# A change to a kernel

A Trainium2 kernel in raw Bass. Each change is traced through the code before it is run; then its result is given, and at the end why.

## The inputs

From the reference program:

~~~python
D_MODEL = 1024
BATCH = 1
SEQ = 256
DEPTH = 2
GRID_W = 64
CTX_LEN = 256
N_MIXERS = 2
N_MOD = 9
D_FF = 2816
GMLP_D_FF = 6 * D_MODEL
GMLP_HALF = GMLP_D_FF // 2
CHUNK = 128
GMLP_GROUPS = 8
HEAD_DIM = 128
N_HEADS = D_MODEL // HEAD_DIM
N_KV_HEADS = 2
Q_DIM = N_HEADS * HEAD_DIM
KV_DIM = N_KV_HEADS * HEAD_DIM
ROPE_THETA = 10000.0
Q_BLOCK = 128
LN_EPS = 1e-5
RMS_EPS = 1e-6
ALPHA = (2.0 * DEPTH) ** 0.25
BETA = (8.0 * DEPTH) ** -0.25
N_A = (DEPTH + 1) // 2
N_B = DEPTH // 2
EPS = 1e-6
NEG_INF = -1e30
HEAD_DIM_2 = 64
ATT_HEADS = 8
ATT_WIDTH = ATT_HEADS * HEAD_DIM_2
MOBA_BLOCK = 256
MOBA_TOPK = 3
MOBA_Q_CHUNK = 32
CONV_WIDTH = 256
CONV_GROUPS = 4
CONV_KERNEL = 31
GLA_HEADS = 4
GLA_DK = 64
GLA_DV = 64
GLA_KWIDTH = GLA_HEADS * GLA_DK
GLA_VWIDTH = GLA_HEADS * GLA_DV
GLA_GATE_RANK = 16
GLA_TAU = 16.0
GLA_CHUNK = 64
MIX_WIDTH = ATT_WIDTH + CONV_WIDTH + GLA_VWIDTH
FFN_RES = 0.5
_drawn_inputs = setup_inputs
def setup_inputs(seed=0):
    out = dict(first_inputs(seed))
    for name, value in second_inputs(seed + 1).items():
        if name != "x":
            out[name + "_2"] = value
    return out
def setup_inputs(seed=0):
    import zlib
    import numpy as np
    out = dict(_drawn_inputs(seed))
    spreads = {}
    factors = {'ctx': 4.063,
     'b_mod': 3.234,
     'gmlp_ln_g': 8.0,
     'gmlp_ln_b': 8.0,
     'gmlp_b_s': 8.0,
     'attn_q_norm': 8.0,
     'attn_k_norm': 8.0,
     'ffn1_norm_2': 5.497,
     'mix_norm_2': 3.299,
     'q_norm_2': 8.0,
     'k_norm_2': 8.0,
     'conv_b_2': 8.0,
     'conv_norm_g_2': 19.009,
     'conv_norm_b_2': 49.742,
     'gla_gate_b_2': 7.935,
     'gla_out_norm_2': 7.383,
     'ffn2_norm_2': 5.323}
    for name, (base, spread) in spreads.items():
        noise = np.random.default_rng([zlib.crc32(name.encode()), seed]).standard_normal(out[name].shape)
        drawn = base * np.exp(spread * noise) if base else spread * noise
        out[name] = __import__('jax').numpy.asarray(drawn.astype(out[name].dtype))
    for name, factor in factors.items():
        out[name] = (out[name] * factor).astype(out[name].dtype)
    return out
~~~

## The kernel

This version passes the check below. Parts that the changes do not touch are left out, as marked.

~~~python
from contextlib import ExitStack
import numpy as np
import concourse.bass as bass
from concourse import mybir
P = 128
B2 = 6
F32 = mybir.dt.float32
F32R = mybir.dt.float32r
I32 = mybir.dt.int32
ALU = mybir.AluOpType
ACT = mybir.ActivationFunctionType
AX = mybir.AxisListType
D = 1024
KD = D // P
T = 256
# ... lines 16 to 24 left out
HEADS, KV_HEADS, HD = 8, 2, 128
QKV = (HEADS + 2 * KV_HEADS) * HD
M_HEADS, M_HD = 8, 64
G_HEADS, G_D = 4, 64
# ... lines 29 to 37 left out
CW = 256
def plan():
    subs = []
    for l in range(DEPTH):
# ... lines 42 to 44 left out
        subs.append(dict(block=1, layer=l, kind="ffn", part=0, streams=both, post=both))
        subs.append(dict(block=1, layer=l, kind=mixer, part=1, streams=both, post=(0,) if last else both))
        subs.append(dict(block=1, layer=l, kind="ffn", part=2, streams=(0,) if last else both,
                         post=(0,) if last else both))
    for l in range(DEPTH):
        for part, kind in enumerate(("ffn", "mix", "ffn")):
            subs.append(dict(block=2, layer=l, kind=kind, part=part, streams=(0,), post=(0,)))
    n = dict(unit=FIRST, inq=FIRST, h=FIRST, sg=0, group=0, pre=0, tr=0, item=0, mix=0)
    for i, s in enumerate(subs):
# ... lines 54 to 81 left out
    return subs
class Items(list):
    def __init__(self, block):
        self.d, self.masked = (HD, False) if block == 1 else (M_HD, True)
        n = HEADS if block == 1 else M_HEADS
        super().__init__((h, t, (t + 1) * P if self.masked else 2 * T) for h in range(n) for t in range(TT))
        self.scale = self.d ** -0.5
class Stages:
    def __init__(self, sem, names):
        self.sem, self.names, self.at = sem, names.split(), 0
# ... lines 92 to 94 left out
    def skip(self, name):
        assert self.names[self.at] == name, (name, self.names[self.at])
        self.at = (self.at + 1) % len(self.names)
    def wait(self, eng, name, turn):
        eng.wait_ge(self.sem, turn * len(self.names) + self.names.index(name) + 1)
class Steps:
    def __init__(self, eng, sem, start=0):
        self.eng, self.sem, self.n, self.loop = eng, sem, start, None
    def value(self, n=None):
        n = self.n if n is None else n
        return n if self.loop is None else n + self.loop[0] * self.loop[1]
# ... lines 106 to 113 left out
    def enter(self, i, each):
        self.loop = (i, each)
        self.first = self.n
    def leave(self, times):
        i, each = self.loop
        assert self.n - self.first == each, (self.n - self.first, each)
        self.n, self.loop = self.first + each * times, None
def program(nc, ins, out, subs):
    u_end = subs[-1]["n_unit"] + dict(ffn=33, gmlp=72, attn=12, mix=16)[subs[-1]["kind"]]
    with ExitStack() as ctx:
        def sb(name, shape, dt=F32):
            return ctx.enter_context(nc.sbuf_tensor(name, shape, dt))
        def sem(name):
            return ctx.enter_context(nc.semaphore(name))
        x = sb("x", [P, 2, TT, D])
# ... lines 129 to 131 left out
        mraw = sb("mraw", [P, 2, 2, D])
        acc = sb("acc", [P, 2, D])
        biasrow = sb("biasrow", [P, D])
        gate = sb("gate", [P, 2, D])
        lnp = sb("lnp", [P, 2, D])
        modc = sb("modc", [P, 2, 3, 2, KD])
        prea = sb("prea", [P, 2, KD])
        gaincol = sb("gaincol", [P, KD])
        cvec = sb("cvec", [P, 3, KD])
        svec = sb("svec", [P, 3, KD])
        sg = sb("sg", [P, 2, 512])
        ht = sb("ht", [P, 2, 512])
        ident = sb("ident", [P, P])
        ones = sb("ones", [P, P])
# ... lines 146 to 159 left out
        cgh_, cgl_ = sb("cgh", [P, KD * 16], F32R), sb("cgl", [P, KD * 16], F32R)
        cgh, cgl = cgh_[:], cgl_[:]
        def alias(*shapes):
            with ExitStack() as a:
                return [a.enter_context(nc.sbuf_tensor(n, s, d)) for n, s, d in shapes]
        xh, xl = alias(("xh", [P, KD, 2 * T], F32R), ("xl", [P, KD, 2 * T], F32R))
        qt_t, kt_t, qeo, sc_t, kvs, sts, cg_t = alias(
            ("qt_t", [64, G_HEADS, T], F32), ("kt_t", [64, G_HEADS, T], F32), ("qeo", [64, 2, G_HEADS, T], F32),
            ("sc_t", [P, TT * G_HEADS, P], F32), ("kvs", [64, G_HEADS, 4, G_D], F32),
            ("sts", [64, G_HEADS, 3, G_D], F32), ("cg_t", [32, T], F32))
        q2, k2, tm2, ch_t, cacc, ctok, cw_t = alias(
            ("q2", [64, M_HEADS, T], F32), ("k2", [64, M_HEADS, T], F32), ("tm2", [P, 2, 1024], F32),
            ("ch_t", [P, 2, T + 32], F32), ("cacc", [P, 2, T], F32), ("ctok", [P, TT, 256], F32),
# ... lines 173 to 178 stand in the diff
                                     ("v1", [P, GM_HALF], F32), ("gb", [P, 2, GM_GROUP], F32))
        v = (v0, v1)
        ql, kvc, _, qt1, kt1, tm1 = alias(("ql", [P, TT, QKV], F32), ("kvc", [P, TT, 2 * KV_HEADS * HD], F32),
                                        ("at_z", [P, TT, D], F32), ("qt1", [P, HEADS, T], F32),
                                        ("kt1", [P, KV_HEADS, 2 * T], F32), ("tm1", [P, 2, 1280], F32))
        proj, om, gg, e1, e2, e3, kt, ke = alias(
            ("proj", [P, TT, 3072], F32), ("om", [P, TT, D], F32), ("gg", [P, TT, 256], F32),
            ("e1", [P, TT, 256], F32), ("e2", [P, TT, 256], F32), ("e3", [P, TT, 256], F32),
            ("kt", [P, TT, 256], F32), ("ke", [P, 2, TT, 256], F32))
        bsrow = mraw[0:1, 0, 0]
        ps = ctx.enter_context(nc.psum_tensor("ps", [P, 8, 512], F32))
# ... lines 190 to 197 left out
        hst = place[:, 1808:1856].rearrange("p (a b) -> p a b", a=8)
        hmv = place[:, 1856:1872].rearrange("p (a b) -> p a b", a=8)
        hrs = place[:, 1872:1880]
        tm_ang = place[:, 1880:1944].rearrange("p (t f) -> p t f", t=TT)
        ang = place[:, 384:512].rearrange("p (a t f) -> p a t f", a=2, t=TT)
        wraw_full = [sem("wraw_full0"), sem("wraw_full1")]
        whi_done, wlo_done = sem("whi_done"), sem("wlo_done")
# ... lines 205 to 210 stand in the diff
        pair_free = sem("pair_free")
        sg_ready, h_ready = sem("sg_ready"), sem("h_ready")
        y_evac = sem("y_evac")
        x_ready, z_ready = sem("x_ready"), sem("z_ready")
        tr_done = sem("tr_done")
        tr_act, tr_dve = sem("tr_act"), sem("tr_dve")
        x_mod = sem("x_mod")
# ... lines 218 to 221 left out
        in_full, ident_ready, svec_ready = sem("in_full"), sem("ident_ready"), sem("svec_ready")
# ... lines 223 to 239 left out
        block = ctx.enter_context(nc.Block())
        def mod_of(s):
            w, b = ("w_mod", "b_mod") if s["block"] == 1 else ("ada_w_2", "ada_b_2")
            return ins[w][s["layer"]].rearrange("(p j) n -> p j n", j=KD), ins[b], 3 * D * s["part"]
        def conds(s):
            return (0, 1)[:len(s["streams"])]
        def ffn_w(s):
            l = s["layer"]
            if s["block"] == 1:
# ... lines 249 to 260 left out
        def after(s):
            return subs[s["i"] + 1] if s["i"] + 1 < len(subs) else None
        def loop(eng, n, per, body, steps=None, each=0):
            turns = n // per
            if turns > 1:
                with eng.Fori(0, turns) as i:
                    if steps:
                        steps.enter(i, each)
                    for j in range(per):
                        body(i * per + j, j, i)
                if steps:
                    steps.leave(turns)
            else:
                for j in range(turns * per):
                    body(j, j, 0)
            for j in range(n - turns * per):
                body(turns * per + j, j, turns)
        def split_steps(n, u0, per):
            return (n - per, per) if u0 + n == u_end else (n, 0)
        @block.sync
        def _(sp):
            unit = [FIRST]
            def load_mod(s, sec, q, mu):
                w, b, off = mod_of(s)
                if q == 0:
                    sp.wait_ge(bias_used, sec + (3 * s["i"] + 1))
                    sp.dma_start(biasrow[0:1, :], b[s["layer"]:s["layer"] + 1, bass.ds(sec * D + off, D)])\
                        .then_inc(bias_full, 16)
                sp.wait_ge(mod_used, mu)
                sp.dma_start(mraw[:, q % 2], w[:, 2 * q:2 * q + 2, bass.ds(sec * D + off, D)])\
                    .then_inc(mraw_full[q % 2], 16)
            def load(u, count, halves, by_column=False):
                slot = u % 2
                sp.wait_ge(wlo_done, count)
                for half, a in enumerate(halves):
                    n_a, n_b = a.shape[1], a.shape[2]
                    if by_column:
                        dst = wraw[:, slot].rearrange("p (a t b) -> p a t b", t=2, b=n_b)[:, :, half]
                    else:
                        dst = wraw[:, slot, half * n_a * n_b:(half + 1) * n_a * n_b]\
                            .rearrange("p (a b) -> p a b", a=n_a)
                    sp.dma_start(dst, a).then_inc(wraw_full[slot], 16)
            def phase(n, per, src, mods=None, by_column=False):
                u0 = unit[0]
                def body(idx, j, i):
                    load(u0 + j, idx + u0, src(idx), by_column)
                    if mods is not None:
                        for sec, q in mods_loaded(per, j, i):
                            load_mod(mods, sec, q, sec * 4 + (12 * mods["i"] + q + 1))
                loop(sp, n, per, body)
# ... lines 311 to 316 stand in the diff
                sp.dma_start(cvec[:, k], v.rearrange("(p j) -> p j", j=KD)).then_inc(in_full, 16)
            sp.dma_start(x[:, 0], ins["x"][0].rearrange("(t p) d -> p t d", p=P)).then_inc(in_full, 16)
# ... lines 319 to 325 stand in the diff
                    w_in, w_out = ffn_w(s)
                    w_in = w_in.rearrange("(k p) (t m c) -> p k t m c", p=P, t=2, c=P)
                    w_out = w_out.rearrange("(m p) n -> p m n", p=P)
                    m0 = 0
                    for g, n in enumerate(GROUPS):
                        phase(n, 2 if g else 4, lambda idx: [
                            w_in[:, :, t, bass.ds(idx + m0, 1), :].rearrange("p k m c -> p k (m c)")
                            for t in range(2)], None if g else nxt, by_column=True)
                        phase(n // 2, 2, lambda idx: [w_out[:, bass.ds(idx * 2 + (m0 + kk), 1), :] for kk in range(2)])
                        m0 += n
                elif s["kind"] == "gmlp":
# ... lines 337 to 339 left out
                    for k, c in enumerate(s["streams"]):
                        phase(12, 4, lambda idx: [w_in[:, kk:kk + 4, bass.ds(idx * CW + GM_HALF, CW)]
                                                  for kk in (0, 4)], nxt if k == 0 else None)
                        if k == 0:
                            sp.wait_ge(mod_used, 12 * (s["i"] + 2) + 2)
                            sp.dma_start(bsrow, ins["gmlp_b_s"].rearrange("a g p -> a (g p)")).then_inc(bs_full, 16)
                        u0 = unit[0]
                        def group(idx, j, i):
                            sp.wait_ge(gb_used, idx + (GM_STEPS * k + 1))
                            for b, a in enumerate((lng, lnb)):
                                row = a[bass.ds(idx * GM_GROUP, GM_GROUP)].partition_broadcast(P)
                                sp.dma_start(gb[:, b], row).then_inc(gb_full, 16)
# ... lines 352 to 357 left out
                        loop(sp, GM_STEPS, 1, group)
                        unit[0] += 6 * GM_STEPS
                    sp.wait_ge(w_used, unit[0])
                elif s["kind"] == "attn":
                    for g, name in enumerate(("attn_q_norm", "attn_k_norm")):
                        sp.dma_start(hgain[:, g], ins[name][0].partition_broadcast(P)).then_inc(att_full, 16)
                    for t in range(TT):
                        sp.dma_start(rope[:, t], ins["rope_1"].rearrange("a (t p) d -> p t a d", p=P)[:, t])\
# ... lines 366 to 371 left out
                elif s["kind"] == "mix":
                    w_in = ins["mix_w_in_2"][s["layer"]].rearrange("(k p) n -> p k n", p=P)
                    w_out = ins["mix_w_out_2"][s["layer"]].rearrange("(m p) n -> p m n", p=P)
                    phase(12, 4, lambda idx: [w_in[:, kk:kk + 4, bass.ds(idx * CW, CW)] for kk in (0, 4)], nxt)
                    phase(4, 2, lambda idx: [w_out[:, bass.ds(idx * 2 + kk, 1), :] for kk in range(2)])
            sp.wait_ge(x_ready, subs[-1]["n_pre"] + len(subs[-1]["streams"]) + 1)
            sp.dma_start(out[0].rearrange("(t p) d -> p t d", p=P), x[:, 0]).then_inc(out_full, 16)
            sp.wait_ge(out_full, 16)
        @block.gpsimd
        def _(pool):
            steps = Steps(pool, pstep)
            steps.link(pool.memset(ident[:], 0.0))
            steps.link(pool.affine_select(out=ident[:], in_=ident[:], compare_op=ALU.not_equal, fill=1.0, base=0,
                                          pattern=[[-1, P]], channel_multiplier=1))
            pool.memset(ones[:], 1.0).then_inc(ident_ready, 1)
# ... lines 387 to 397 left out
            def split_h(n, q0, h0, width, at):
                def body(idx, j, i):
                    pool.wait_ge(pair_free, idx + (q0 + 2))
                    split(bass.ds(idx * width + at, width), (q0 + j) % 2, width)
                loop(pool, n, 2, body, steps, 2)
            for s in subs:
                if s["block"] == 2:
                    pool.wait_ge(gain_used, s["i"] - B2)
                    g = ins[{0: "ffn1_norm_2", 1: "mix_norm_2", 2: "ffn2_norm_2"}[s["part"]]][s["layer"]]
# ... lines 407 to 409 left out
                else:
                    pool.wait_ge(ln_used, s["i"])
                    for k, name in enumerate(("ln_g", "ln_b")):
                        pool.dma_start(lnp[:, k], ins[name][s["layer"], s["part"]].partition_broadcast(P))\
# ... lines 414 to 420 left out
                elif s["kind"] == "gmlp":
                    for k, c in enumerate(s["streams"]):
                        u0, q0 = s["n_unit"] + 36 * k + 12, s["n_inq"] + 24 * k + 12
                        power()
                        def group(idx, j, i):
                            pool.wait_ge(w_used, idx * 6 + u0)
                            for q in range(3):
                                pool.wait_ge(pair_free, idx * 3 + (q0 + q + 2))
                                pool.tensor_tensor(scrap[:], mhalf[:, 0:TT], mhalf[:, 0:TT], ALU.add)
                                split(slice(q * 512, (q + 1) * 512), q % 2, 512)
                        loop(pool, GM_STEPS, 1, group, steps, 3)
                elif s["kind"] == "attn":
                    power(nrm[:].rearrange("p a b -> p (a b)"), TT * 16)
                elif s["kind"] == "mix":
                    turn, l = s["n_mix"], s["layer"]
                    pool.wait_ge(x_ready, s["n_pre"] + 1)
                    loads = [(cg_raw.rearrange("p (k c) -> p k c", k=KD),
# ... lines 438 to 440 left out
                             (out_norm, ins["gla_out_norm_2"][l].partition_broadcast(P)),
                             (hgain[:, 0, 0:M_HD], ins["q_norm_2"][l].partition_broadcast(P)),
                             (hgain[:, 1, 0:M_HD], ins["k_norm_2"][l].partition_broadcast(P)),
                             (conv_norm[:, 0], ins["conv_norm_g_2"][l].partition_broadcast(P)),
                             (conv_norm[:, 1], ins["conv_norm_b_2"][l].partition_broadcast(P))]
                    if turn == 0:
                        loads += [(pos[:], ins["positions_2"][0].rearrange("(t p) -> p t", p=P)),
                                  (freqs, ins["rope_freqs_2"][0].partition_broadcast(P))]
                    with nc.allow_non_contiguous_dma("small tables"):
                        for to, a in loads:
                            pool.dma_start(to, a).then_inc(mix_full, 16)
# ... lines 452 to 468 left out
                if s["block"] == 1:
                    for c in s["post"]:
                        power()
        @block.scalar
        def _(act):
# ... lines 474 to 479 left out
            def phase(n, u0, per, evac=None):
# ... lines 481 to 485 left out
                if u0 + n == u_end:
                    loop(act, n - 1, per, body)
                    body(n - 1, (n - 1) % per, 0, False)
                else:
                    loop(act, n, per, body)
            act.wait_ge(in_full, 5 * 16)
            act.activation(svec[:], cvec[:], ACT.Silu).then_inc(svec_ready, 1)
            act.sem_inc(whi_done, FIRST)
            act.wait_ge(wraw_full[0], 16 * FIRST + 32)
            act.activation(wh[:, 0], wraw[:, 0], ACT.Copy).then_inc(whi_done, 1)
            def prepare_half(s, k, c, source=None):
# ... lines 497 to 499 left out
                for kc in range(4):
                    last = act.activation(ptmp[:, c, kc], ps[:, kc // 2, (kc % 2) * T:(kc % 2 + 1) * T], ACT.Identity,
                                          bias=modc[:, s["i"] % 2, 0, c, kc:kc + 1], scale=prea[:, c, kc:kc + 1])
                last.then_inc(tr_act, 1)
                split_input(r, c)
            def split_input(r, c):
                for half, ready in enumerate((tr_act, tr_dve)):
                    act.wait_ge(ready, r + 1)
                    act.activation(xh[:, 4 * half:4 * half + 4, c * T:(c + 1) * T], ptmp[:, c, 4 * half:4 * half + 4],
                                   ACT.Copy).then_inc(pre_hi, 1)
            def copies(u0, q0, to):
                def evac(idx, j, i):
                    pair = (q0 + j) % 2
                    act.wait_ge(w_used, idx + (u0 + 1))
                    act.activation(to[:, :, bass.ds(idx * CW, CW)], ps[:, 2 * pair:2 * pair + 2, 0:CW], ACT.Copy)\
# ... lines 515 to 528 left out
            for s in subs:
                if s["block"] == 2:
# ... lines 531 to 550 left out
                elif s["kind"] == "gmlp":
                    for k, c in enumerate(s["streams"]):
# ... lines 553 to 572 left out
                        loop(act, GM_STEPS, 1, group)
# ... lines 574 to 584 left out
                elif s["kind"] == "mix":
# ... lines 586 to 598 left out
                    stage("softplus", act.activation(e1[:], e1[:], ACT.Ln, bias=ones[:, 0:1]))
# ... lines 600 to 616 left out
                    copy_output(s["n_tr"] + 1)
                    phase(4, u0 + 12, 2)
        @block.vector
        def _(dve):
            steps = Steps(dve, vstep)
            dve.memset(st[:], 0.0).then_inc(gb_used, 1)
            dve.sem_inc(wlo_done, FIRST + 1)
# ... lines 624 to 632 stand in the diff
                dve.wait_ge(mraw_full[q % 2], sec * 32 + 16 * (n // 2 + q // 2 + 1))
                if q == 0:
                    dve.wait_ge(bias_full, sec * 16 + 16 * (3 * s["i"] + 1))
                else:
                    dve.wait_ge(mod_used, sec * 4 + (n + q + 2))
                for jj in range(2):
                    for c in cs:
                        v = 2 if s["block"] == 2 else c
                        op = dve.scalar_tensor_tensor(out=acc[:, c], in0=mraw[:, q % 2, jj],
                                                      scalar=svec[:, v, 2 * q + jj:2 * q + jj + 1],
                                                      in1=biasrow[:] if q == jj == 0 else acc[:, c],
                                                      op0=ALU.mult, op1=ALU.add)
                    if jj == 1:
                        op.then_inc(mod_used, 1)
                    elif q == 0:
                        op.then_inc(bias_used, 1)
                        dve.wait_ge(bias_used, sec + (3 * s["i"] + 2))
                    else:
                        steps.link(op)
            def mod_end(s, sec):
                dve.wait_ge(cols_ready, sec + (3 * s["i"] + 1))
                nc_ = len(conds(s))
                dst = modc[:, s["i"] % 2, bass.ds(sec, 1), 0:nc_, :].rearrange("p a c k -> p (a c k)")
                dve.tensor_copy(dst, ps[:, 4, 0:nc_ * KD]).then_inc(mcol_done, 1)
# ... lines 657 to 661 left out
            def phase(n, u0, per, evac=None, mods=None, marks=0):
                def body(idx, j, i, split=True):
                    if split:
                        split_next(u0 + idx) if isinstance(idx, int) else split_next(u0 + j, i, per)
                    if mods is not None:
                        for sec, q in mods_taken(per, j, i):
                            mod_unit(mods, sec, q)
                    if evac:
                        evac(idx, j, i)
                    if mods is not None and section_done(per, j, i) is not None:
                        mod_end(mods, section_done(per, j, i))
                each = marks + (3 if mods is not None else 0)
                if u0 + n == u_end:
                    loop(dve, n - 1, per, body, steps, each)
                    body(n - 1, (n - 1) % per, 0, False)
                else:
                    loop(dve, n, per, body, steps, each)
            def factors(s):
                b, nc_ = s["i"] % 2, len(conds(s))
                dve.wait_ge(mcol_done, 3 * s["i"] + 3)
                if s["block"] == 1:
                    op = dve.tensor_scalar(prea[:, 0:nc_], modc[:, b, 1, 0:nc_], 1.0, None, ALU.add)
                else:
                    dve.wait_ge(gain_full, 16 * (s["i"] - B2 + 1))
                    op = dve.scalar_tensor_tensor(out=prea[:, 0], in0=modc[:, b, 1, 0], scalar=1.0, in1=gaincol[:],
                                                  op0=ALU.add, op1=ALU.mult)
                op.then_inc(x_mod, 1)
                dve.wait_ge(x_mod, s["i"] + 1)
                if s["block"] == 2:
                    dve.sem_inc(gain_used, 1)
            def split_input(r, c):
                for half in range(2):
                    dve.wait_ge(pre_hi, 2 * r + 1 + half)
                    at = slice(4 * half, 4 * half + 4)
                    dve.tensor_tensor(xl[:, at, c * T:(c + 1) * T], ptmp[:, c, at],
                                      xh[:, at, c * T:(c + 1) * T].bitcast(F32), ALU.subtract).then_inc(pre_ready, 1)
            def prepare_half(s, k, c):
                r = s["n_tr"] + k
                dve.wait_ge(tr_done, r + 1)
                for kc in range(4, 8):
                    last = dve.tensor_scalar(ptmp[:, c, kc], ps[:, kc // 2, (kc % 2) * T:(kc % 2 + 1) * T],
                                             prea[:, c, kc:kc + 1], modc[:, s["i"] % 2, 0, c, kc:kc + 1],
                                             ALU.mult, ALU.add)
# ... lines 705 to 707 left out
            def gates(s):
                dve.wait_ge(gate_ps, s["i"] + 1)
                for c in range(len(s["post"])):
                    op = dve.tensor_scalar(gate[:, c], ps[:, 4 + 2 * c:6 + 2 * c].rearrange("p a b -> p (a b)"),
                                           0.5 if s["kind"] == "ffn" else 1.0, None, ALU.mult)
                steps.link(op)
            def take_y(s, streams, bank0, u, first):
                dve.wait_ge(w_used, u)
                for k, c in enumerate(streams):
                    for t in range(TT):
                        b = bank0 + 4 * k + 2 * t
                        m = steps.mark(dve.tensor_tensor(z[:, t], ps[:, b:b + 2].rearrange("p a b -> p (a b)"),
                                                         gate[:, c], ALU.mult))
                    for t in range(TT):
                        steps.wait(m - 1 + t)
                        op = dve.scalar_tensor_tensor(out=x[:, c, t], in0=x[:, c, t],
                                                      scalar=ALPHA if first and s["block"] == 1 else 1.0,
                                                      in1=z[:, t], op0=ALU.mult, op1=ALU.add)
                        m2 = steps.mark(op)
                    steps.wait(m2)
                dve.sem_inc(y_evac, 1)
            n_power = [0]
            def layer_norm(s):
                dve.wait_ge(ln_full, 32 * (s["i"] + 1))
                for c in s["post"]:
                    for t in range(TT):
                        for half in range(2):
                            m = steps.mark(dve.bn_stats(st[:, t, half], x[:, c, t, half * 512:(half + 1) * 512]))
# ... lines 736 to 739 left out
                    dve.tensor_scalar(rstd[:], mv[:, :, 1], LN_EPS, None, ALU.add).then_inc(var_ready, 1)
# ... lines 741 to 745 left out
                    for k, op in enumerate((ALU.mult, ALU.add)):
# ... lines 747 to 750 left out
                dve.sem_inc(ln_used, 1)
            def root_mean_square(s):
                dve.wait_ge(ssq_ready, TT * (s["i"] - B2 + 1))
                dve.tensor_scalar(rstd[:], rstd[:], 1.0 / D, RMS_EPS, ALU.mult, ALU.add).then_inc(var_ready, 1)
# ... lines 755 to 759 left out
                dve.sem_inc(z_ready, 1)
            def head_squares(src, nh, d, to, buf):
                steps.link(dve.tensor_tensor(buf[:, 0:nh * d], src, src, ALU.mult))
                return steps.mark(dve.reduce_sum(to, buf[:, 0:nh * d].rearrange("p (h d) -> p h d", h=nh), axis=AX.X))
            def head_factors(d):
                steps.link(dve.tensor_scalar(nrm[:], nrm[:], 1.0 / d, RMS_EPS, ALU.mult, ALU.add))
                dve.sem_inc(var_ready, 1)
# ... lines 767 to 772 left out
            def rotate_heads(a, nh, d, cos, sin, buf):
                half = d // 2
                a = a.rearrange("p (h r d) -> p h r d", h=nh, r=2)
                lo, hi = a[:, :, 0], a[:, :, 1]
                c, s_ = (w.unsqueeze(1).broadcast_to([P, nh, half]) for w in (cos, sin))
# ... lines 778 to 783 left out
                steps.link(dve.tensor_tensor(hi, hi, b[:, 0], ALU.add))
            def softmax_items(n0, items, to):
                def maximum(n):
                    h, t, keys = items[n]
                    dve.wait_ge(s_ps, n0 + n + 1)
                    if items.masked:
                        own = ps[:, n % 2, keys - P:keys]
                        steps.link(dve.tensor_tensor(own, own, causal, ALU.add))
# ... lines 792 to 796 left out
                for n, (h, t, keys) in enumerate(items):
# ... lines 798 to 803 left out
                    dve.tensor_scalar(to[:, t, h * items.d:(h + 1) * items.d], ps[:, 4 + n % 2, 0:items.d],
# ... lines 805 to 811 left out
            def rope_tables():
# ... lines 813 to 818 left out
                steps.link(dve.tensor_scalar(k, a, 1.0 / (2 * np.pi), ROUND, ALU.mult, ALU.add))
                steps.link(dve.tensor_scalar(k, k, ROUND, None, ALU.subtract))
                for i, part in enumerate(TURN):
                    steps.link(dve.scalar_tensor_tensor(out=r, in0=k, scalar=-part, in1=r if i else a,
                                                        op0=ALU.mult, op1=ALU.add))
                steps.link(dve.tensor_scalar(k, r, np.pi / 2, None, ALU.add))
                steps.link(dve.tensor_scalar(a, k, np.pi, -2 * np.pi, ALU.is_gt, ALU.mult))
                steps.link(dve.tensor_tensor(k, k, a, ALU.add))
                steps.link(dve.tensor_scalar(ang, ang, PI_BELOW, -PI_BELOW, ALU.min, ALU.max))
                dve.sem_inc(ang_ready, 1)
# ... lines 829 to 843 stand in the diff
            for s in subs:
                nxt = after(s)
                factors(s)
                if s["block"] == 2:
                    root_mean_square(s)
                for k, c in enumerate(s["streams"]):
                    prepare_half(s, k, c)
# ... lines 851 to 868 left out
                elif s["kind"] == "gmlp":
                    for k, c in enumerate(s["streams"]):
# ... lines 871 to 882 left out
                        dve.tensor_scalar(rstd[:], mv[:, :, 1], LN_EPS, None, ALU.add).then_inc(var_ready, 1)
# ... lines 884 to 886 left out
                        def group(idx, j, i):
# ... lines 888 to 893 left out
                            for b, op in enumerate((ALU.mult, ALU.add)):
# ... lines 895 to 898 left out
                            dve.sem_inc(gb_used, 1)
                            dve.sem_inc(vg_ready, 1)
# ... lines 901 to 910 left out
                        loop(dve, GM_STEPS, 1, group, steps, 6)
# ... lines 912 to 938 left out
                elif s["kind"] == "mix":
# ... lines 940 to 987 left out
                    for n in (1, 2):
                        for h in range(G_HEADS):
                            before = kvs[:, h, 0] if n == 1 else sts[:, h, 1]
                            op = dve.scalar_tensor_tensor(out=sts[:, h, n], in0=before, scalar=decay[:, h * 4 + n:h * 4 + n + 1],
                                                          in1=kvs[:, h, n], op0=ALU.mult, op1=ALU.add)
# ... lines 993 to 1035 left out
                    dve.sem_inc(MV.sem, 1)
# ... lines 1037 to 1047 left out
                    steps.link(dve.tensor_scalar(hrs, hmv[:, :, 1], RMS_EPS, None, ALU.add))
                    dve.sem_inc(var_ready, 1)
# ... lines 1050 to 1053 left out
                    for j, op in enumerate((ALU.mult, ALU.add)):
# ... lines 1055 to 1061 left out
                if s["block"] == 1:
                    layer_norm(s)
                dve.sem_inc(x_ready, len(nxt["streams"]) if nxt else 1)
        @block.tensor
        def _(pe):
            def parts(w_hi, w_lo, x_hi, x_lo):
                return (w_hi, x_hi), (w_lo, x_hi), (w_hi, x_lo)
            def columns(s, sec):
                pe.wait_ge(mod_used, sec * 4 + (12 * s["i"] + 6))
                for c in conds(s):
                    for k in range(KD):
                        m = pe.matmul(ps[:, 4, c * KD + k:c * KD + k + 1], acc[:, c, k * P:(k + 1) * P],
                                      ones[:, 0:1], start=True, stop=True)
                m.then_inc(cols_ready, 1)
            def gate_rows(s):
                pe.wait_ge(mcol_done, 3 * s["i"] + 3)
                pe.wait_ge(y_evac, s["n_group"])
                for c in range(len(s["post"])):
                    for half in range(2):
                        m = pe.matmul(ps[:, 4 + 2 * c + half], ones[:], acc[:, c, half * 512:(half + 1) * 512],
                                      start=True, stop=True)
                m.then_inc(gate_ps, 1)
            def transposes(s):
                for k, c in enumerate(s["streams"]):
                    r = s["n_tr"] + k
                    pe.wait_ge(x_ready, s["n_pre"] + k + 1)
                    if s["block"] == 2:
# ... lines 1089 to 1091 left out
                    src = x[:, c] if s["block"] == 1 else z
                    transpose_stream(src)
            def transpose_stream(src):
                for t in range(TT):
                    for kc in range(KD):
                        off = (kc % 2) * T + t * P
                        m = pe.transpose(ps[:, kc // 2, off:off + P], src[:, t, kc * P:(kc + 1) * P], ident[:])
                m.then_inc(tr_done, 1)
            def features(slot, bank, r, tokens, width):
                for k in range(KD):
                    at = slice(k * CW + r * P, k * CW + (r + 1) * P)
                    for p, (a, b) in enumerate(parts(wh[:, slot, at], wl[:, slot, at], xh[:, k, tokens], xl[:, k, tokens])):
                        m = pe.matmul(ps[:, bank, 0:width], a, b, start=k == p == 0, stop=k == KD - 1 and p == 2)
                return m
            def features_phase(n, u0, q0, width, per, mods=None):
                def body(idx, j, i):
# ... lines 1108 to 1110 left out
                    for r in range(2):
                        m = features(slot, 2 * pair + r, r, slice(0, width), width)
                    m.then_inc(w_used, 1)
                    if mods is not None and section_done(per, j, i) is not None:
                        columns(mods, section_done(per, j, i))
                loop(pe, n, per, body)
            def tokens_phase(n, u0, q0, c, per, mods=None):
                def body(idx, j, i):
# ... lines 1119 to 1121 left out
                    for t in range(TT):
                        at = slice(c * T + t * P, c * T + (t + 1) * P)
                        for k in range(KD):
                            w = slice(k * CW, (k + 1) * CW)
                            for p, (b, a) in enumerate(parts(wh[:, slot, w], wl[:, slot, w], xh[:, k, at], xl[:, k, at])):
                                m = pe.matmul(ps[:, 2 * pair + t, 0:CW], a, b, start=k == p == 0,
                                              stop=k == KD - 1 and p == 2)
                    m.then_inc(w_used, 1)
                    if mods is not None and section_done(per, j, i) is not None:
                        columns(mods, section_done(per, j, i))
                loop(pe, n, per, body)
            def out_unit(u, count, width, bank0, chunk0, ready, start=False, stop=False, halves=None):
# ... lines 1134 to 1136 left out
                for t in range(width // P):
                    for kk in range(2):
                        at = slice((chunk0 + kk) * width + t * P, (chunk0 + kk) * width + (t + 1) * P)
                        x_hi, x_lo = halves(chunk0 + kk, t) if halves else (hh[:, at], hl[:, at])
                        for half in range(2):
                            w = slice(kk * D + half * 512, kk * D + (half + 1) * 512)
                            for p, (b, a) in enumerate(parts(wh[:, slot, w], wl[:, slot, w], x_hi, x_lo)):
                                m = pe.matmul(ps[:, bank0 + 2 * t + half], a, b, start=start and kk == p == 0,
                                              stop=stop and kk == 1 and p == 2, skip_group_check=not start and not stop)
                m.then_inc(w_used, 1)
            def add_zero(banks, start):
                for b in banks:
                    for at in range(0, 512, P):
                        m = pe.matmul(ps[:, b, at:at + P], zeros[:], zeros[:], start=start and at == 0, stop=not start,
                                      skip_group_check=True)
# ... lines 1152 to 1157 left out
            def attention(n0, items, q, k, v):
# ... lines 1159 to 1166 left out
                for n, (h, t, keys) in enumerate(items):
# ... lines 1168 to 1170 left out
                    for a in range(0, keys, P):
                        m = pe.transpose(ps[:, 2 + n % 2, a:a + P], sg[:, n % 2, a:a + P], ident[:])
# ... lines 1173 to 1178 left out
                    for c in range(keys // P):
                        m = pe.matmul(ps[:, 4 + n % 2, 0:items.d], ht[:, n % 2, c * P:(c + 1) * P], v(h, c),
                                      start=c == 0, stop=c == keys // P - 1)
                    m.then_inc(o_ps, 1)
            pe.wait_ge(ident_ready, 2)
            pe.wait_ge(ws_full, 16)
            for g in range(SG_GROUPS):
                m = pe.transpose(ps[:, g // 4, (g % 4) * P:(g % 4 + 1) * P],
# ... lines 1187 to 1194 stand in the diff
                gate_rows(s)
                transposes(s)
                pe.wait_ge(pre_ready, 2 * (s["n_tr"] + len(s["streams"])))
                if s["kind"] == "ffn":
                    W = T * len(s["streams"])
                    both = W == 2 * T
                    m0, u0 = 0, s["n_unit"]
                    for g, n in enumerate(GROUPS):
# ... lines 1203 to 1207 left out
                        if g == 0 and nxt:
                            pe.wait_ge(mcol_done, 3 * s["i"] + 6)
# ... lines 1210 to 1213 left out
                elif s["kind"] == "gmlp":
                    for k, c in enumerate(s["streams"]):
# ... lines 1216 to 1220 left out
                        if k == 0 and nxt:
                            pe.wait_ge(mcol_done, 3 * s["i"] + 6)
                        add_zero(range(4, 8), True)
                        def group(idx, j, i):
                            for q in range(3):
# ... lines 1226 to 1230 left out
                                for r in range(2):
                                    features(slot, 2 * pair + r, r, slice(c * T, (c + 1) * T), T)
                                for r in range(2):
                                    m = 2 * q + r
                                    g = idx * 2 + m // 3
                                    for t in range(TT):
                                        to = ps[:, 2 * pair + r, T + t * P:T + (t + 1) * P]
                                        pe.matmul(to, vg[:, t, m * P:(m + 1) * P],
                                                  wst[:, bass.ds(g, 1), :].rearrange("p a b -> p (a b)"),
                                                  start=True, stop=False)
                                        last = pe.matmul(to, ones[0:1, :], bsrow[:, bass.ds(g * P, P)],
# ... lines 1242 to 1246 left out
                        loop(pe, GM_STEPS, 1, group)
                        add_zero(range(4, 8), False).then_inc(y_closed, 1)
                elif s["kind"] == "attn":
# ... lines 1250 to 1254 left out
                    for n in range(HEADS * TT):
                        h, t = divmod(n, TT)
                        pe.transpose(ps[:, n // 4, (n % 4) * P:(n % 4 + 1) * P], ql[:, t, h * HD:(h + 1) * HD], ident[:])
                    for h in range(KV_HEADS):
                        for t in range(2 * TT):
                            src = kvc[:, t] if t < TT else ql[:, t - TT, HEADS * HD:]
                            m = pe.transpose(ps[:, 4 + h, t * P:(t + 1) * P], src[:, h * HD:(h + 1) * HD], ident[:])
# ... lines 1262 to 1264 left out
                    def values(h, c):
                        at = (h // (HEADS // KV_HEADS) + KV_HEADS) * HD
                        src = kvc[:, c] if c < TT else ql[:, c - TT, HEADS * HD:]
                        return src[:, at:at + HD]
# ... lines 1269 to 1274 left out
                elif s["kind"] == "mix":
# ... lines 1276 to 1278 left out
                    for t in range(TT):
                        at = slice(t * P, (t + 1) * P)
                        for k in range(KD):
                            w = slice(k * 16, (k + 1) * 16)
                            for p, (b, a) in enumerate(parts(cgh[:, w], cgl[:, w], xh[:, k, at], xl[:, k, at])):
                                m = pe.matmul(ps[:, 5, t * 16:(t + 1) * 16], a, b, start=k == p == 0,
                                              stop=k == KD - 1 and p == 2)
                    MP.done("cg", m)
                    MV.wait(pe, "cgt", turn)
                    for t in range(TT):
                        m = pe.transpose(ps[0:16, 6, t * P:(t + 1) * P], cg_tok[:, t * 16:(t + 1) * 16], ident[:])
# ... lines 1290 to 1296 left out
                    for t in range(TT):
                        for bank, mask in ((5, tri), (6, suf)):
                            pe.matmul(ps[:, bank, t * T:(t + 1) * T], mask, gg[:, t], start=True, stop=True)
                        for h in range(G_HEADS):
                            at = (h * TT + t) * 2
                            m = pe.matmul(ps[0:64, 7, at:at + 2], gg[:, t, h * G_D:(h + 1) * G_D], tri[:, 63:P:64],
# ... lines 1303 to 1305 left out
                    for bank, src in ((0, e1), (2, kt)):
                        for h in range(G_HEADS):
                            for t in range(TT):
                                at = (h % 2) * T + t * P
                                m = pe.transpose(ps[0:64, bank + h // 2, at:at + P], src[:, t, h * G_D:(h + 1) * G_D], ident[:])
# ... lines 1311 to 1313 left out
                    for t in range(TT):
                        for h in range(G_HEADS):
# ... lines 1316 to 1318 left out
                            for j in range(2):
                                at = (h % 2) * T + (2 * t + j) * G_D
                                m = pe.matmul(ps[0:64, 6 + h // 2, at:at + G_D], ke[:, j, t, h * G_D:(h + 1) * G_D], cv,
# ... lines 1322 to 1324 left out
                    for t in range(TT):
                        for h in range(G_HEADS):
                            to = ps[:, t, h * G_D:(h + 1) * G_D]
                            pe.matmul(to, sc_t[:, t * G_HEADS + h], proj[:, t, 2560 + h * G_D:2560 + (h + 1) * G_D],
                                      start=True, stop=False)
                            for j in range(0 if t else 1, 2):
                                n = 2 * t + j
                                state = kvs[:, h, 0] if n == 1 else sts[:, h, n - 1]
                                m = pe.matmul(to, qeo[:, j, h, t * P:(t + 1) * P], state, start=False, stop=j == 1)
                    MP.done("o", m)
                    MV.wait(pe, "shaped", turn)
                    for g in range(2):
                        for h in range(M_HEADS):
                            for t in range(TT):
                                at = (h % 2) * T + t * P
                                src = proj[:, t, g * 512 + h * M_HD:g * 512 + (h + 1) * M_HD]
                                m = pe.transpose(ps[0:64, 4 * g + h // 2, at:at + P], src, ident[:])
# ... lines 1342 to 1386 left out
~~~

## The check

Each version is built for the chip and then run in the instruction-level simulator with its race detector on. The run must end, and the outputs must be finite and agree with the reference within bounds. A version can fail by a data race, a semaphore race, a deadlock, NaN or inf, wrong values, a read of memory that it has not written, or a refusal by the build. The simulator fills memory that was never written with NaN and refuses most reads of bytes that still belong to an earlier tile. The race detector takes semaphore waits and drains, with what follows from them, as order. Queue order serves between TensorE's matmuls and transposes, except in the row-tile case below; on another engine it does not order a compute instruction's write after an earlier compute instruction's read, whatever the distance. It also counts as data races, when nothing orders them, two engines on one PSUM bank and 32-partition quadrant, reads included; two matmuls from different row tiles of one tiling mode into one bank and quadrant; and two Pool instructions in which different Q7 cores both read or both write the same 16 partitions, the cores being counted from each operand's start partition. A wait on an engine's compute instruction covers its earlier compute instructions. Most reads of SBUF or PSUM bytes last written under another tensor's name are refused, padding included.

## Change 1, to the kernel above

~~~diff
--- before.py
+++ after.py
@@ -173,6 +173,7 @@
             ("cw_t", [P, 2, 32], F32))
         sb("place_of_inputs", [P, 2 * KD * 2 * T])
         hh, hl = alias(("hh", [P, 12 * 512], F32R), ("hl", [P, 12 * 512], F32R))
+        first_w, = alias(("first_w", [P, 6, 2, D], F32))
         ptmp, z = alias(("ptmp", [P, 2, KD, T], F32), ("z", [P, TT, D], F32))
         _, v0, vg, _, v1, gb = alias(("gm_hh", [P, 1536], F32), ("v0", [P, GM_HALF], F32),
                                      ("vg", [P, TT, GM_GROUP], F32), ("gm_hl", [P, 1536], F32),
@@ -205,6 +206,8 @@
         w_used = sem("w_used")
         mraw_full = [sem("mraw_full0"), sem("mraw_full1")]
         mod_used = sem("mod_used")
+        first_full = [sem("first_full%d" % i) for i in range(6)]
+        first_used, first_bias = sem("first_used"), sem("first_bias")
         bias_full, bias_used = sem("bias_full"), sem("bias_used")
         cols_ready, mcol_done = sem("cols_ready"), sem("mcol_done")
         gate_ps = sem("gate_ps")
@@ -311,6 +314,9 @@
                 unit[0] += n
             for full in wraw_full:
                 sp.sem_inc(full, 16 * FIRST)
+            for full in mraw_full:
+                sp.sem_inc(full, 64)
+            sp.sem_inc(bias_full, 32)
             for k, name in enumerate(("c", "c_ctx", "c_2")):
                 v = ins[name]
                 v = v.rearrange("a n -> (a n)") if len(v.shape) == 2 else v
@@ -319,7 +325,16 @@
             sp.dma_start(x[:, 1], ins["ctx"][0].rearrange("(t p) d -> p t d", p=P)).then_inc(in_full, 16)
             sp.dma_start(ht[:].rearrange("p a b -> p (a b)").rearrange("p (g q) -> p g q", g=SG_GROUPS),
                          ins["gmlp_w_s"][0].rearrange("g p q -> p g q")).then_inc(ws_full, 16)
-            loop(sp, 12, 4, lambda idx, j, i: load_mod(subs[0], i, j, idx + 1))
+            w, b, off = mod_of(subs[0])
+            sp.dma_start(gate[0:1].rearrange("p a b -> p (a b)"), b[subs[0]["layer"]:subs[0]["layer"] + 1, off:off + 2 * D])\
+                .then_inc(first_bias, 16)
+            for n in range(8):
+                if n % 2 == 0:
+                    load_mod(subs[0], 2, n // 2, n // 2 + 9)
+                if n >= 6:
+                    sp.wait_ge(first_used, n - 5)
+                at = off + n // 4 * D
+                sp.dma_start(first_w[:, n % 6], w[:, 2 * (n % 4):2 * (n % 4) + 2, at:at + D]).then_inc(first_full[n % 6], 16)
             for s in subs:
                 nxt = after(s)
                 if s["kind"] == "ffn":
@@ -624,9 +639,9 @@
             dve.sem_inc(pair_free, FIRST + 1)
             dve.sem_inc(h_ready, FIRST + 1)
             dve.sem_inc(w_used, FIRST)
-            dve.sem_inc(mod_used, 2)
+            dve.sem_inc(mod_used, 2 + 8)
             steps.link(dve.memset(biasrow[:], 0.0))
-            dve.sem_inc(bias_used, 1)
+            dve.sem_inc(bias_used, 1 + 2)
             def mod_unit(s, sec, q):
                 cs = conds(s)
                 n = 12 * s["i"]
@@ -829,15 +844,16 @@
                 dve.wait_ge(rope2_ready, 1)
             dve.wait_ge(in_full, 5 * 16)
             dve.wait_ge(svec_ready, 1)
-            def first_mods(idx, j, i):
-                mod_unit(subs[0], i, j)
-                if j == 3:
-                    mod_end(subs[0], i)
-            loop(dve, 12, 4, first_mods, steps, 3)
+            for q in range(4):
+                mod_unit(subs[0], 2, q)
             for half in range(2):
                 dve.wait_ge(wst_ps, half + 1)
                 dve.tensor_copy(wst[:, 4 * half:4 * half + 4].rearrange("p a b -> p (a b)"), ps[:, half])\
                     .then_inc(wst_ready, 1)
+            for sec in range(2):
+                dve.wait_ge(cols_ready, sec + 1)
+                dve.tensor_copy(modc[:, 0, sec].rearrange("p c k -> p (c k)"), ps[:, 4 + sec, 0:2 * KD]).then_inc(mcol_done, 1)
+            dve.sem_inc(mcol_done, 1)
             dve.sem_inc(x_ready, len(subs[0]["streams"]))
             dve.wait_ge(whi_done, FIRST + 1)
             dve.tensor_tensor(wl[:, 0], wraw[:, 0], wh[:, 0].bitcast(F32), ALU.subtract).then_inc(wlo_done, 1)
@@ -1187,8 +1203,28 @@
                                  ht[:, g // 4, (g % 4) * P:(g % 4 + 1) * P], ident[:])
                 if g % 4 == 3:
                     m.then_inc(wst_ps, 1)
-            for sec in range(3):
-                columns(subs[0], sec)
+            pe.wait_ge(svec_ready, 1)
+            vs = slice(2, 3) if subs[0]["block"] == 2 else slice(0, 2)
+            for n in range(8):
+                sec, q = divmod(n, 4)
+                pe.wait_ge(first_full[n % 6], 16 * (n // 6 + 1))
+                for kc in range(KD):
+                    to = ps[:, 4 + sec, kc:kc + KD + 1:KD] if subs[0]["block"] == 1 else ps[:, 4 + sec, kc:kc + 1]
+                    for jj in range(2):
+                        m = pe.matmul(to, first_w[:, n % 6, jj, kc * P:(kc + 1) * P], svec[:, vs, 2 * q + jj],
+                                      start=q == jj == 0, stop=False, skip_group_check=True)
+                m.then_inc(first_used, 1)
+                if q == 3:
+                    pe.wait_ge(first_bias, 16)
+                    for kc in range(KD):
+                        to = ps[:, 4 + sec, kc:kc + KD + 1:KD] if subs[0]["block"] == 1 else ps[:, 4 + sec, kc:kc + 1]
+                        at = sec * D + kc * P
+                        m = pe.matmul(to, gate[0:1].rearrange("p a b -> p (a b)")[:, at:at + P],
+                                      ones[0:1, 0:2 if subs[0]["block"] == 1 else 1], start=False, stop=True,
+                                      skip_group_check=True)
+                    m.then_inc(cols_ready, 1)
+            pe.sem_inc(cols_ready, 1)
+            pe.wait_ge(mod_used, 14)
             pe.wait_ge(wst_ready, 2)
             for s in subs:
                 nxt = after(s)
~~~

### Trace

1. The diff, hunk by hunk.
- Memory: `first_w` is [P, 6, 2, D] F32, placed over the `hh`/`hl` region.
- Semaphores: six `first_full`, plus `first_used` and `first_bias`.
- Sync start: `mraw_full` += 64 each, `bias_full` += 32.
- Sync loads: the twelve first modulation loads become one bias load into `gate[0:1]`, eight loads into `first_w` and four `load_mod` calls for section 2.
- Vector start: `mod_used` begins at 10 and `bias_used` at 3.
- Vector body: only section 2 goes through `mod_unit`. Sections 0 and 1 are copied from PSUM banks 4 and 5 to `modc`, then `mcol_done` gets one more.
- Tensor: matmuls of `first_w` by `svec` into banks 4 and 5, a bias matmul per column, `sem_inc(cols_ready, 1)`, and a wait for `mod_used` 14.

2. Does `first_w` fit and is it free? It takes 6*2*1024*4 = 49152 bytes per partition. `hh` plus `hl` take 2*12*512*4 = 49152 bytes, so nothing grows. `ptmp` starts at the same place. ScalarE and VectorE write it only after `tr_done`, and its increment sits on a transpose that follows all the new matmuls on PE. PE completes in order, so the `first_w` reads are finished by then. The bytes PE reads are written by DMA under the name `first_w`, and PE waits for `first_full`.

3. Slot reuse. Loads 0..5 use slots 0..5. Load 6 waits `first_used` >= 1 (matmuls of n=0 complete, slot 0), and load 7 waits for 2 (slot 1). PE at n=6 waits `first_full[0]` >= 16*(1+1) = 32, and at n=0 waits for 16. Only one load per slot is in flight. The slot logic holds.

4. Counts for section 2. `load_mod(subs[0], 2, q, q+9)` waits `mod_used` 9, 10, 11, 12 against a start of 10, so q=2 needs unit 0 done and q=3 needs unit 1. `bias_used` 3 is met by 1+2. VectorE waits `bias_full` 2*16+16 = 48 = 32+16. It waits `mraw_full[q%2]` 64+16*(q//2+1), which is 80 and 96, matching 64 plus 16 per load. For q=1 it waits `mod_used` 8+3 = 11, which unit 0 gives, and the last unit gives 14. The PE wait of 14 is met before `gate_rows` reads `acc`.

5. Is there a cycle? Sync at n=4 waits for VectorE unit 0, which needs `svec` and the q=0 load, both issued earlier. Sync at n=6 waits for PE n=0, which needs load 0, `svec_ready` and the earlier `wst` transposes. VectorE's `wst_ps` waits are met by those transposes. PE's wait for 14 comes from VectorE units that do not depend on `cols_ready`. No circular wait appears.

6. Operands. The stationary `first_w[:, slot, jj, 128 columns]` is [128,128] and the moving `svec[:, 0:2, 2q+jj]` is [128,2]. The output columns kc and kc+8 are two per partition. For the bias, K=1: `gate[0:1]` has 2048 elements, `at` runs to 1920+128 = 2048, and `ones[0:1, 0:2]` matches. All are F32 in SBUF starting at partition 0. The column layout c*8+k matches the copy of 16 columns into `modc[:, 0, sec]`.

7. PSUM accumulation: do the partial sums survive? The flag is `start=q == jj == 0`, inside `for kc in range(KD)`. For section 0, bank 4:
- n=0, kc=0, jj=0: start clears the written bits of the whole bank, writes columns 0 and 8 and sets their bits. jj=1 adds.
- n=0, kc=1, jj=0: start again clears the bits of the whole bank, columns 0 and 8 included, then writes 1 and 9. jj=1 adds.
- This continues to n=0, kc=7. Afterwards only columns 7 and 15 have their bits set; the data of the others remain, with bits clear.
- n=1 (q=1), kc=0, jj=0, start=False: the bit of columns 0 and 8 is clear, so the matmul overwrites. The q=0 sum is gone. jj=1 adds.
- kc=1..6 meet the same fate, while kc=7 accumulates properly.
- n=2, n=3 and the bias add onto the now-set bits.

The Trainium skill's PSUM page states this rule: `first_mm` clears bits over the 2 KiB bank for the written quadrants, and a later matmul without it overwrites where the bit is clear. `add_zero` in the unchanged code uses `start and at == 0`, once per bank. `skip_group_check=True` removes a group check, not the clearing.

8. Size of the error. For 7 of 8 column groups the products of rows j=0,1 of 8 are lost, a quarter of the contraction, in shift and scale of both streams. Section 1, in bank 5, repeats it at n=4 and n=5. `factors` then builds `prea` from `modc` section 1, and `prepare_half` applies both. The values stay finite, but all features of the first sublayer outside the last 128 are modulated wrongly.

9. Order of the increments on `cols_ready`. Section ends increment through matmuls; then `pe.sem_inc(cols_ready, 1)` follows with no wait on the last matmul. VectorE waits for 1, then 2. Can section 0's increment plus the bare one meet the wait for 2 before section 1's last matmul ends? The skill's PSUM page says a sequencer-only increment can fire while matmuls are in flight. If `sem_inc` is such an instruction, VectorE may read bank 5 early. The printed lines do not show how the builder lowers `sem_inc`, so this stays possible rather than certain. The extra `mcol_done` increment is harmless: its first waits ask for 3, which needs both copies.

10. Other bank neighbours. VectorE reads bank 4 while PE writes bank 5, which differ. The `wst` copies read banks 0 and 1. `gate_rows` writes banks 4..7 only after `mcol_done` 3. `gate` is overwritten by `gates` only after `gate_ps`, which follows PE's bias reads in order.

11. Weighing. Step 7 is certain on every schedule: the repeated start in one bank drops the first quarter of the sum. Step 9 would be reported earlier if the detector treats the bare increment as unordered, and ranks second. The forecast is finite but wrong outputs.

Verdict before the run: it gives wrong values (chance of passing: 4 in 100).

### Result

The version failed with a semaphore race.

~~~text
SemaphoreRace: PE (I-10305) increments semaphore 118:cols_ready from 2 to 3 and is not ordered after DVE (I-6015)'s wait for it >= 1, which can be met by PE (I-10227) (incremented it to 1) and also by this update: on hardware the wait may pass after either.
~~~

## Trying a fix

Step 9 found it: I-10305 is `pe.sem_inc(cols_ready, 1)`, I-10227 section 0's closing matmul, and I-6015 VectorE's wait for 1. A repair must order the bare increment after both `cols_ready` waits; `mcol_done` 3 does. Step 7's repeated start, which this report hides, is mended too.

~~~diff
--- before.py
+++ after.py
@@ -1213,5 +1213,5 @@
                     for jj in range(2):
                         m = pe.matmul(to, first_w[:, n % 6, jj, kc * P:(kc + 1) * P], svec[:, vs, 2 * q + jj],
-                                      start=q == jj == 0, stop=False, skip_group_check=True)
+                                      start=kc == q == jj == 0, stop=False, skip_group_check=True)
                 m.then_inc(first_used, 1)
                 if q == 3:
@@ -1224,4 +1224,5 @@
                                       skip_group_check=True)
                     m.then_inc(cols_ready, 1)
+            pe.wait_ge(mcol_done, 3)
             pe.sem_inc(cols_ready, 1)
             pe.wait_ge(mod_used, 14)
~~~

VectorE reaches `mcol_done` 3 only after both `cols_ready` waits and copies, none of which needs the third increment, so the new PE wait orders it without a cycle. Waiting for 3 also counts VectorE's own bare increment. One start per bank leaves later columns' bits clear for their first write and then lets every product and the bias add up. All totals stay the same. The remaining risk is another fault that the race report hid. Chance of passing: 84 in 100.

The patched version passed the check.

The run confirms that the race is gone, and both patched lines passed together; neither was run alone, and the patched version was not run on a chip. The new wait cures the race. It gives up no TensorE work, since `gate_rows` makes the same wait before its first matmul. The single start per bank follows the PSUM rule, but no run showed step 7's wrong values. Step 9 tested only the wait for 2; the reported one is for 1. The "must" before the patch was too strict: the bare increment could also have been ordered after the increments that the waits counted.

## Why change 1 failed

The deciding rule comes from the message and from how a counting wait works: an update that a wait did not count, but that can also meet it, has to be ordered after that wait, or after the increments that it counted. Before the change all three first `cols_ready` increments rode on matmuls in `columns`, which complete in order.

A chip can be harmed too (not run). The PSUM page says a sequencer's increment can fire with a matmul in flight, so the wait for 2 can pass early. VectorE would then copy an unfinished bank 5, or collide with PE there.

The trace in hindsight. Step 9 quoted the right line but left it "possible rather than certain" because the lowering of `sem_inc` was not printed. The detector needs only the missing order, and the PSUM page that the step cited already denies completion order. Step 9 also tested only the wait for 2, while the same update can meet the wait for 1. Step 11 therefore ranked wrong values first, though a race stops the run before any output is compared.

Step 7's fault stands by the PSUM page, but the race report ended the run first, so its effect was not shown.

To carry over. When a change adds a bare `sem_inc` on any engine to bring a semaphore up to a later count, check that it is ordered after every earlier wait on that semaphore, or after the increments that the wait counted. Compute instructions issued ahead of it on the same engine, such as these matmuls, do not give that order by themselves.
